# A change to a kernel

A Trainium2 kernel in raw Bass. Each change is traced through the code before it is run; then its result is given, and at the end why.

## The inputs

From the reference program:

~~~python
D_MODEL = 1024
BATCH = 1
SEQ = 512
DEPTH = 1
DEC_BATCH = 8
DEC_SEQ = 1
PAST_LEN = 2048
PAGE_SIZE = 128
H_A = 4
DK_A = 128
DV_A = 128
W_QK_A = H_A * DK_A
W_V_A = H_A * DV_A
C_CONV = 2 * W_QK_A + W_V_A
CONV_W = 4
CHUNK = 64
H_B = 8
HD_B = 64
W_B = H_B * HD_B
MOBA_BLOCK = 256
MOBA_TOPK = 3
Q_BLOCK = 64
ROPE_THETA = 500000.0
ROT_DIM = HD_B // 4
D_FF = 4 * D_MODEL
EPS = 1e-6
SPLIT_SIZES = (C_CONV, W_V_A, H_A, H_A, W_B, W_B, W_B, D_MODEL, D_MODEL)
N_IN = C_CONV + W_V_A + 2 * H_A + 3 * W_B + 2 * D_MODEL
F32 = jnp.float32
kernel_name = 'hybrid_gated_delta_moba_step'
_drawn_inputs = setup_inputs
def setup_inputs(seed: int = 0) -> dict:
    key = jax.random.key(seed)
    keys = jax.random.split(key, 20)
    n_pages = PAST_LEN // PAGE_SIZE
    n_pool = (DEC_BATCH * n_pages * 5) // 4
    def normal(k, shape, scale):
        return jax.random.normal(k, shape, F32) * scale
    def gain(k, shape):
        return 1.0 + normal(k, shape, 0.02)
    perm = jax.random.permutation(keys[4], n_pool)
    page_table = perm[:DEC_BATCH * n_pages].reshape(DEC_BATCH, n_pages).astype(jnp.int32)
    dt = jnp.exp(jax.random.uniform(keys[9], (DEPTH, H_A), F32, math.log(1e-3), math.log(1e-1)))
    return {
        'x_prompt': normal(keys[0], (BATCH, SEQ, D_MODEL), 1.0),
        'x_sample': normal(keys[1], (DEC_BATCH, DEC_SEQ, D_MODEL), 1.0),
        'cache_k': normal(keys[2], (DEPTH, n_pool, PAGE_SIZE, H_B, HD_B), 1.0),
        'cache_v': normal(keys[3], (DEPTH, n_pool, PAGE_SIZE, H_B, HD_B), 1.0),
        'page_table': page_table,
        'state_delta': normal(keys[5], (DEPTH, DEC_BATCH, H_A, DK_A, DV_A), 0.05),
        'state_conv': normal(keys[6], (DEPTH, DEC_BATCH, CONV_W - 1, C_CONV), 1.0),
        'norm1_w': gain(keys[7], (DEPTH, D_MODEL)),
        'w_in': normal(keys[8], (DEPTH, D_MODEL, N_IN), D_MODEL ** -0.5),
        'conv_w': normal(keys[10], (DEPTH, CONV_W, C_CONV), CONV_W ** -0.5),
        'a_log': jnp.log(jax.random.uniform(keys[11], (DEPTH, H_A), F32, 1.0, 16.0)),
        'dt_bias': dt + jnp.log(-jnp.expm1(-dt)),
        'delta_norm_w': gain(keys[12], (DEPTH, DV_A)),
        'w_proj_a': normal(keys[13], (DEPTH, W_V_A, D_MODEL), W_V_A ** -0.5),
        'w_proj_b': normal(keys[14], (DEPTH, W_B, D_MODEL), W_B ** -0.5),
        'w_out': normal(keys[15], (DEPTH, D_MODEL, D_MODEL), D_MODEL ** -0.5),
        'norm2_w': gain(keys[16], (DEPTH, D_MODEL)),
        'w_up': normal(keys[17], (DEPTH, D_MODEL, D_FF), D_MODEL ** -0.5),
        'w_down': normal(keys[18], (DEPTH, D_FF, D_MODEL), D_FF ** -0.5),
        'norm_f_w': gain(keys[19], (D_MODEL,)),
    }
def setup_inputs(seed=0):
    import zlib
    import numpy as np
    out = dict(_drawn_inputs(seed))
    spreads = {}
    factors = {'delta_norm_w': 65.478,
     'norm2_w': 9.353,
     'norm_f_w': 23.397,
     'cache_k': 4.447,
     'cache_v': 4.073}
    for name, (base, spread) in spreads.items():
        noise = np.random.default_rng([zlib.crc32(name.encode()), seed]).standard_normal(out[name].shape)
        drawn = base * np.exp(spread * noise) if base else spread * noise
        out[name] = jnp.asarray(drawn.astype(out[name].dtype))
    for name, factor in factors.items():
        out[name] = (out[name] * factor).astype(out[name].dtype)
    return out
~~~

## The kernel

This version passes the check below. Parts that the changes do not touch are left out, as marked.

~~~python
from contextlib import ExitStack
import numpy as np
import concourse.bass as bass
from concourse import mybir
ALU = mybir.AluOpType
ACT = mybir.ActivationFunctionType
AX = mybir.AxisListType
F32 = mybir.dt.float32
F32R = mybir.dt.float32r
I32 = mybir.dt.int32
U8 = mybir.dt.uint8
P = 128
DM = 1024
SEQ = 512
NS = 8
NT = SEQ + NS
KT = DM // P
# ... lines 18 to 20 left out
HA, DA = 4, 128
CC = 3 * HA * DA
CW = 4
HB, DB = 8, 64
WB = HB * DB
# ... lines 26 to 30 left out
EPS = 1e-6
# ... lines 32 to 35 left out
NA = HB * SEQ // P
# ... lines 37 to 43 left out
U_GATE = N1
U_MERGE = U_GATE + 16
U_OUT = U_MERGE + 8
U_MLP = U_OUT + 8
NU = U_MLP + 64
K_ID, K_ONE, K_TRI, K_CAUS, K_STRICT, K_INCT, K_LT8, K_ROPE = 0, 128, 256, 384, 512, 640, 768, 832
K_PAGE = K_ROPE + 5 * ROT
K_N = K_PAGE + HB
# ... lines 52 to 70 left out
U_C, U_Z, U_TURN = 13, 25, 7
NC12, NWOVEN = U_Z - U_C, N1 - U_C
# ... lines 73 to 84 left out
    for i, at in enumerate(quarters):
        fill[at].append(("gate", 4 + i))
    for name, at in (("sm_prep", 2), ("sm_bcast", 4), ("sm_bc", 4), ("sm_delta", 9), ("sm_osq", 9), ("sm_osum", 10), ("sm_oms", 11),
                     ("sel_turn", 24), ("sel_red", 25), ("sel2_turn", 26), ("select", 27), ("bias", 29), ("lg_bias", 30),
                     ("lg_exp", 30), ("row_sums", 31), ("den", 32), ("den_out", 33), ("sm_oroot", 36), ("sm_on", 37),
                     ("sm_oh", 40), ("sm_onl", 41)):
# ... lines 91 to 97 left out
        at = 33 + 13 * r // 5
# ... lines 99 to 135 left out
def hybrid_step(nc, const_f, const_m, x_prompt, x_sample, cache_k, cache_v, page_table, state_delta, state_conv,
# ... lines 137 to 140 left out
    qb_dram = nc.dram_tensor("qb_dram", [NS, WB], F32, kind="Internal").ap()
# ... lines 142 to 144 left out
    with ExitStack() as ctx:
        pos = [16512]
        def at(name, shape, dt=F32, offset=None):
            size = int(np.prod(shape[1:])) * (1 if dt == U8 else 4)
            if offset is None:
                offset = pos[0]
                pos[0] += (size + 31) // 32 * 32
            return nc.alloc_sbuf_tensor_at(name, shape, dt, offset=offset)
        w_raw = at("w_raw", [P, 4, KT, P])
# ... lines 154 to 167 left out
        cf = at("cf", [P, K_N])
# ... lines 169 to 176 left out
        beta = at("beta", [P, 5, HA])
# ... lines 178 to 200 left out
        sn2 = at("sn2", [P, 64], F32, s_at)
        bd64 = at("bd64", [NS, 64], F32, s_at + 256)
        eg8 = at("eg8", [NS, HA], F32, s_at + 512)
# ... lines 204 to 212 left out
        kq = at("kq", [P, NS * HA, 2])
        sbc = at("sbc", [P, 96])
        dl = at("dl", [P, 32])
        r2 = pos[0]
# ... lines 217 to 223 left out
        bd8 = at("bd8", [NS, NS, P], F32, r2 + 4096)
        pmt = at("pmt", [NS, 2, P], F32, r2 + 8192)
# ... lines 226 to 231 left out
        r1 = pos[0]
# ... lines 233 to 236 left out
        sq_ = [at("sqb0", [P, HA, DA], F32, r1 + 20480), at("sqb1", [P, HA, DA], F32, r1 + 26624)]
        st = at("st", [P, 2, HA, DA], F32, r1 + 22528)
        tm = at("tm", [P, NCH, CC], F32, r1 + 28672)
# ... lines 240 to 246 stand in the diff
        scr = at("scr", [3 * NS, CC], F32, r1 + 70144)
        rtmp = at("rtmp", [P, 2, SEQ], F32, r1 + 28672)
        otmp = at("otmp", [NS, WB], F32, r1 + 32768)
        qt = at("qt", [P, 4, SEQ], F32, r1 + 61568)
        kt = at("kt", [P, 4, SEQ], F32, r1 + 69760)
        d0 = r1 + 61568
        qgt = at("qgt", [P, 2, HA, P], F32, d0)
        Dm = at("Dm", [P, 2, HA, P], F32, d0 + 4096)
# ... lines 255 to 263 stand in the diff
        sqc = at("sqc", [P, 2 * HA, DA], F32, d0 + 16384)
        gate_b = at("gate_b", [P, 8, NT], F32, d0)
        mh = at("mh", [P, KT, NT], F32R, r1)
# ... lines 267 to 277 left out
        def bank(b, n=512, rows=P):
            return ps[0:rows, b * 512:b * 512 + n]
        def unit_ps(b):
            return ps[:, b * 1024 + 256:b * 1024 + 256 + NT]
        ident, ones = cf[:, K_ID:K_ID + P], cf[:, K_ONE:K_ONE + P]
        def sem(name):
            return ctx.enter_context(nc.semaphore(name))
        def bc(ap, shape):
            return ap.broadcast_to(shape)
# ... lines 287 to 291 left out
        w_landed = [sem(f"w_landed{i}") for i in range(4)]
        kv_landed = [sem(f"kv_landed{i}") for i in range(4)]
        a_own, v_own, g_own = sem("a_own"), sem("v_own"), sem("g_own")
        w_split_hi, w_split_lo, unit_done = sem("w_split_hi"), sem("w_split_lo"), sem("unit_done")
        unit_out = sem("unit_out")
        names = """x_squares eps_set x_roots y_ready y_turned ht_turned ht_out xn_ready xh_out xl_out mq_turned mt_out mts_out vn_out rope_k
            k_prod k_red tap_out conv_out th_out silu_out tm_turned tm_out qk_turned qk_out att_sums att_max att_exp pt_turned
            pt_out att_pv onb_h_out onb_l_out sel_turned pv_done sq_out sq_red gu_ready gb_sums
# ... lines 300 to 315 stand in the diff
        once_sem = {engine: sem(f"{engine}_steps") for engine in once}
        once_at = {name: (engine, i) for engine, steps in once.items() for i, name in enumerate(steps)}
        once_done = dict.fromkeys(once, 0)
        def did(name):
            engine, i = once_at[name]
            assert once_done[engine] == i, name
            once_done[engine] += 1
            return once_sem[engine], 1
        def done(name):
            engine, i = once_at[name]
            return once_sem[engine], i + 1
# ... lines 327 to 346 left out
        S_hi, S_lo = w_split_hi, w_split_lo
        def split_high(act, u, base=0):
            s = u % 4
            act.wait_ge(w_landed[s], 32 * (u // 4 + 1) + base * 8)
            if not isinstance(base, int) or base + u >= 2:
                act.wait_ge(unit_done, base + (u - 1))
            act.activation(w_high[:, u % 2], w_raw[:, s], ACT.Copy).then_inc(S_hi, 1)
        def split_low(dve, u, base=0):
            dve.wait_ge(S_hi, base + (u + 1))
            dve.tensor_tensor(w_low[:, u % 2], w_raw[:, u % 4], w_high[:, u % 2].bitcast(F32),
                              ALU.subtract).then_inc(S_lo, 1)
# ... lines 358 to 373 left out
        def turned_half(k, half):
            first = 2048 * (1 - half) + 256 * k
# ... lines 376 to 388 left out
        def _(sp):
# ... lines 390 to 425 left out
            groups = 4
# ... lines 427 to 433 left out
            for n in range(NA):
                if n and n % 2 == 0 and U_C + 5 + n // 2 < U_GATE + 4:
                    load_unit(sp, U_C + 5 + n // 2)
# ... lines 437 to 444 stand in the diff
                    for i in range(2):
                        page = sp.value_load(pt[0:1, bass.ds(b * 16 + value_page(r, i), 1)], min_val=0, max_val=npool - 1)
# ... lines 447 to 449 left out
            for r in range(8):
# ... lines 451 to 454 left out
                for i in range(2):
                    page = sp.value_load(pt[0:1, value_page(r, i):value_page(r, i) + 1], min_val=0, max_val=npool - 1)
                    sp.dma_start(ring[:, r % 4, i, :], cv[bass.ds(page, 1), :, :].rearrange("o l c -> l (o c)"))\
                        .then_inc(kv_landed[r % 4], 16)
            with sp.Fori(1, NS) as b:
# ... lines 460 to 482 stand in the diff
            sp.dma_start(y_sample.rearrange("b s d -> (b s) d"), ys[:]).then_inc(stored, 16)
            sp.wait_ge(S["y_dve"], 2)
            sp.dma_start(y_prompt[0, P:2 * P, :], yy[:, 1]).then_inc(stored, 16)
            sp.wait_ge(stored, 16 * 8)
# ... lines 487 to 489 left out
        def _(g):
# ... lines 491 to 501 left out
            def rotate_keys():
                g.wait_ge(S["mt_out"], 8)
                g.wait_ge(S["rope_k"], 1)
                x = mtqk[:, :, WB:].rearrange("p t (h d) -> p t h d", d=DB)
                tmp = [rtmp[:, i].rearrange("p (t h d) -> p t h d", t=4, d=HALF) for i in range(2)]
                c4 = [bc(rope[:, 0:4, o:o + HALF].rearrange("p t (o d) -> p t o d", o=1), [P, 4, HB, HALF])
                      for o in (0, HALF)]
                rotate(x, c4[0], c4[1], [tmp[0][:, :, 0:8], tmp[0][:, :, 8:16], tmp[1][:, :, 0:8], tmp[1][:, :, 8:16]])\
                    .then_inc(S["rope_k"], 1)
            def rotate_new_key():
                g.wait_ge(S["mts_out"], 8)
                x = mts[:, WB:2 * WB].rearrange("b (h d) -> b h d", d=DB)
                cs = [bc(rope[0:NS, 4:5, o:o + HALF], [NS, HB, HALF]) for o in (0, HALF)]
                rotate(x, cs[0], cs[1], [t[0:NS, :].rearrange("b (h d) -> b h d", d=HALF) for t in (s1, s2, s3, s4)])\
# ... lines 516 to 521 stand in the diff
                behind[taken + 1] = u + 3
                taken += keys_in_unit(u)
            for n in range(NA):
                if n and n % 2 == 0:
                    behind[taken + keys_in_step(n)] = U_C + 2 + n // 2
# ... lines 527 to 538 stand in the diff
                        .then_inc(S["k_prod"], 1)
# ... lines 540 to 543 left out
            for stage, c in delta_order():
                if stage == "turn":
# ... lines 546 to 549 left out
                    g.tensor_tensor(vv, vv, wide(beta[:, c]), ALU.mult).then_inc(S["v_scaled"], 1)
# ... lines 551 to 553 left out
                    g.wait_ge(S["gl_out"], c + 1)
# ... lines 555 to 560 stand in the diff
        @block.scalar
        def _(act):
# ... lines 563 to 589 left out
            def kept_raw(i):
                t, part = divmod(i, 2)
# ... lines 592 to 595 left out
            def turned_out(m):
# ... lines 597 to 599 left out
                src = bank(4 + m % 2).rearrange("p (t c) -> p t c", t=4)
                dst = mtqk[:, :, m * P:(m + 1) * P] if m < 8 else mtv[:, :, (m - 8) * P:(m - 7) * P]
# ... lines 602 to 608 left out
            def head_out(n):
                act.wait_ge(S["qk_turned"], n + 1)
# ... lines 611 to 617 stand in the diff
                    if m >= 2:
                        act.wait_ge(S["mq_turned"], m - 1)
                    A(mq[:, m % 2], mix_ps(u), ACT.Copy).then_inc(unit_out, 1)
                    if kind == "v":
                        act.wait_ge(unit_out, u + 1)
                        A(vnew_s[:, j], mq[:, m % 2, SEQ:NT], ACT.Copy).then_inc(S["vn_out"], 1)
                        act.wait_ge(S["vn_out"], j + 1)
                else:
# ... lines 626 to 633 stand in the diff
                if u == 4:
                    act.wait_ge(S["ht_out"], 10)
                    act.dma_start(ht_dram, ht[:]).then_inc(ht_kept, 16)
                if u == 7:
                    act.wait_ge(*done("ba_out"))
                    A(beta[:], ba[:, :, 0:HA], ACT.Tanh, scale=0.5).then_inc(*did("sig_out"))
# ... lines 640 to 642 left out
                    A(gt[:], gt[:], ACT.Ln, bias=1.0).then_inc(*did("sp_out"))
# ... lines 644 to 649 stand in the diff
                act.wait_ge(unit_done, U_C + m + 1)
                if m >= 2:
                    act.wait_ge(S["tm_turned"], m - 1)
                A(cvr[:, m % 2], woven_ps(m)[:, 0:SEQ], ACT.Copy, scale=fw[:, R_CW + 36 + m:R_CW + 37 + m])\
                    .then_inc(S["tap_out"], 1)
                A(tail[:, m], woven_ps(m)[:, SEQ - 3:NT], ACT.Copy).then_inc(unit_out, 1)
# ... lines 656 to 659 left out
            def z_tanh(m):
                act.wait_ge(unit_done, U_C + m + 1)
                A(zs[:, m - NC12], woven_ps(m), ACT.Tanh, scale=0.5).then_inc(unit_out, 1)
            def turned_probs(n):
                act.wait_ge(S["pt_turned"], n + 1)
                if n >= 2:
                    act.wait_ge(S["att_pv"], n - 1)
                M = (n // HB + 1) * P
# ... lines 668 to 673 stand in the diff
                A(prob[:, n % 2, 0:N], score_bank(n, N), ACT.Exp, bias=nbias[:, n % 3:n % 3 + 1],
                  accum_out=rs[:, n:n + 1]).then_inc(S["att_exp"], 1)
            def attention_high(c):
                act.wait_ge(S["att_turned"], c + 1)
                if c == 0:
# ... lines 679 to 684 stand in the diff
            act.dma_start(k_prompt[0, 0].rearrange("(t p) h d -> p t (h d)", p=P), mtqk[:, :, WB:])\
# ... lines 686 to 693 stand in the diff
                turned_probs(n)
                if n + 1 < NA:
# ... lines 696 to 730 left out
            act.wait_ge(*done("ssr_in"))
            A(qks[:], qks[:], ACT.Sqrt)
            A(sn2[:], sn2[:], ACT.Sqrt).then_inc(*did("ssr_out"))
            attention_high(3)
            act.wait_ge(S["pt_turned"], NA)
# ... lines 736 to 744 stand in the diff
                    load_unit(act, u + 4)
                act.wait_ge(unit_done, u + 1)
                if n == 3:
                    act.wait_ge(*done("sm_kv"))
                A((gate_a if n < 8 else gate_b)[:, n % 8], gate_ps(n), ACT.Tanh, scale=0.5).then_inc(S["gate_out"], 1)
                split_high(act, u + 2)
# ... lines 751 to 754 left out
            for i, (stage, c) in enumerate(delta_order()):
# ... lines 756 to 796 left out
                for what, k in filled[i]:
# ... lines 798 to 812 left out
                    elif what == "tail_out":
                        act.wait_ge(*done(f"tail_turned{k}"))
                        act.wait_ge(S["k_prod"], GROUPS)
                        A(cst[:, 512 * k:512 * k + 512], bank(7, 512, 3 + NS), ACT.Copy).then_inc(*did(f"tail_out{k}"))
# ... lines 817 to 819 left out
                            act.dma_start(sc_sample[0, :, 2, :], cst[3:3 + NS, :]).then_inc(stored_cs, 16)
# ... lines 821 to 830 stand in the diff
            A(onb_h[:, :, SEQ:NT], s4[:, 0:32].rearrange("p (c b) -> p c b", c=4), ACT.Copy).then_inc(*did("os_h"))
            gate(15)
            for j in range(8):
                split_high(act, U_MERGE + j + 2)
                act.wait_ge(S["mix_ready"], j + 1)
                A(mh[:, j], mx_[:], ACT.Copy, scale=0.5).then_inc(S["mh_out"], 1)
# ... lines 837 to 878 left out
        def _(v):
            link = Link(v, v_own)
            TT, TS, STT = v.tensor_tensor, v.tensor_scalar, v.scalar_tensor_tensor
# ... lines 882 to 1009 left out
            def normalise_rows(q_t):
# ... lines 1011 to 1017 left out
                TT(att_n[:].rearrange("p (h d) -> p h d", h=HB), rows_bank.rearrange("p (h d) -> p h d", h=HB),
                   bc(rrs[:].rearrange("p (h o) -> p h o", o=1), [P, HB, DB]), ALU.mult).then_inc(S["att_norm"], 1)
            def maxima(n):
                N = (n // HB + 1) * P
                v.wait_ge(S["att_sums"], n + 1)
                link(TT(score_bank(n)[:, N - P:N], score_bank(n)[:, N - P:N], cf[:, K_CAUS:K_CAUS + P], ALU.add))
                if n >= 3:
# ... lines 1025 to 1036 stand in the diff
                m = (n - 1) // 2
                if n + 2 < NA:
# ... lines 1039 to 1050 left out
                if n == 25:
                    v.wait_ge(unit_out, U_C + NC12)
                    link(v.tensor_copy(xp4[:, :, :, 3], tail[:, :, 3:]))
                    wcv = fw[:, R_CW:R_CW + 48].rearrange("p (i t) -> p t i", t=12)
                    for i in range(CW):
                        link(TT(xp4[:, :, :, i], xp4[:, :, :, i], bc(wcv[:, :, i:i + 1], [P, 12, NS]), ALU.mult))
                    v.tensor_reduce(cvs[:], xp4[:], AX.X, ALU.add).then_inc(*did("sm_conv"))
# ... lines 1058 to 1074 stand in the diff
                    v.tensor_reduce(qks[:, c], sqc[:], AX.X, ALU.add).then_inc(S["sq_red"], 1)
                if h == NORM_AT and q_t >= 1:
                    normalise_rows(q_t - 1)
                if h == TURN_AT and q_t >= 1:
# ... lines 1079 to 1084 stand in the diff
            attention_low(3)
# ... lines 1086 to 1100 left out
                v.tensor_copy(sbc[:], bank(7, 96)).then_inc(*did("sm_bc"))
# ... lines 1102 to 1124 left out
            def reduce_pages():
                for half in range(2):
                    v.wait_ge(S["sel_turned"], half + 1)
                    src = bank(6 + half).rearrange("p (b l) -> p b l", b=4)
# ... lines 1129 to 1134 left out
            def select_blocks():
# ... lines 1136 to 1158 left out
                link(TT(sel[:].rearrange("b (h n) -> b h n", h=HB), sel[:].rearrange("b (h n) -> b h n", h=HB),
# ... lines 1160 to 1166 stand in the diff
                TT(lg[:].rearrange("p b h g -> p (b h g)"), lg[:].rearrange("p b h g -> p (b h g)"),
                   ps[:, 6 * 512:8 * 512], ALU.add).then_inc(*did("lg_biased"))
            def sum_rows():
                v.wait_ge(*done("lg_exp"))
                link(v.tensor_reduce(s1[:], lg[:].rearrange("p b h g -> p (b h) g"), AX.X, ALU.add))
# ... lines 1172 to 1178 stand in the diff
                v.reciprocal(s4[:], bank(7, 64)).then_inc(*did("den_out"))
# ... lines 1180 to 1183 left out
            def head4(ap):
                return ap.rearrange("p (h d) -> p h d", h=HA)
# ... lines 1186 to 1193 left out
            for i, (stage, c) in enumerate(delta_order()):
# ... lines 1195 to 1269 left out
                for what, n in filled[i]:
# ... lines 1271 to 1296 left out
                    elif what == "mask":
# ... lines 1298 to 1324 stand in the diff
            for hh in range(2):
                sl = slice(64 * hh, 64 * hh + 64)
                w_own = s3[sl, :].rearrange("p (b c e) -> p c b e", b=NS, e=2)[:, :, :, hh]
                w_den = s4[sl, :].rearrange("p (b c e) -> p c b e", b=NS, e=2)[:, :, :, hh]
                o4 = s5[sl, :].rearrange("p (c b) -> p c b", c=4)
# ... lines 1330 to 1336 stand in the diff
            TT(onb_l[:, :, SEQ:NT], s4[:, 0:32].rearrange("p (c b) -> p c b", c=4), onb_h[:, :, SEQ:NT].bitcast(F32),
               ALU.subtract).then_inc(*did("os_l"))
            split_low(v, U_MERGE + 1)
            for j in range(8):
                u = U_MERGE + j
                v.wait_ge(unit_done, u + 1)
                v.wait_ge(S["gate_out"], 16)
# ... lines 1344 to 1354 left out
            for j in range(8):
                v.wait_ge(unit_done, U_OUT + j + 1)
                v.wait_ge(ht_landed, 16 * (j + 1))
                TT(ht[:, j], unit_ps((U_OUT + j) % 2), ht[:, j], ALU.add).then_inc(S["h_out"], 1)
                split_low(v, U_OUT + j + 2)
                v.wait_ge(S["sq2_out"], j + 1)
                if j == 0:
                    v.wait_ge(stored, 48)
                    v.tensor_copy(ssum[:], sqh[:, 0]).then_inc(S["ssum_ready"], 1)
                else:
                    v.wait_ge(S["ssum_ready"], j)
                    TT(ssum[:], ssum[:], sqh[:, j % 2], ALU.add).then_inc(S["ssum_ready"], 1)
# ... lines 1367 to 1407 left out
        def _(pe):
            mm, tr = pe.matmul, pe.transpose
# ... lines 1410 to 1426 left out
            def turn_raw(i):
                t, part = divmod(i, 2)
# ... lines 1429 to 1509 left out
            def quarter_unit(i):
                m, part = divmod(i, 4)
# ... lines 1512 to 1520 left out
                first = 2 * part
# ... lines 1522 to 1525 left out
            def gate(n, first=0, last=KT):
                u = U_GATE + n
                if first == 0:
                    pe.wait_ge(S_lo, u + 1)
                    if n < 2:
                        pe.wait_ge(*done(f"z_out{2 + n}"))
                    else:
                        pe.wait_ge(S["gate_out"], n if n < GATES_DELTA else n - 1)
                end = product(pe, u, gate_ps(n), xh[:, first:last], xl[:, first:last], range(first, last),
                              whole=KT, first=first)
                if last == KT:
                    end.then_inc(unit_done, 1)
            def scores(n):
                q_t, h = divmod(n, HB)
                r, N = slice(64 * (h % 2), 64 * (h % 2) + 64), (q_t + 1) * P
                if n >= 2:
# ... lines 1542 to 1549 stand in the diff
                pe.wait_ge(S["att_exp"], n + 1)
                if n >= 1:
                    pe.wait_ge(S["pt_out"], n)
                else:
# ... lines 1554 to 1561 stand in the diff
                    last = tr(bank(6)[:, t * P:(t + 1) * P], prob[:, n % 2, t * P:(t + 1) * P], ident)
                last.then_inc(S["pt_turned"], 1)
            def pv_prompt(n):
                q_t, h = divmod(n, HB)
                pe.wait_ge(S["pt_out"], n + 1)
# ... lines 1567 to 1571 left out
                last.then_inc(S["att_pv"], 1)
            def turn_rows_out(q_t):
                pe.wait_ge(S["att_norm"], q_t + 1)
                pe.wait_ge(S["pt_out"], min(NA, HB * (q_t + 1) + TURN_AT + 1))
# ... lines 1576 to 1588 stand in the diff
                if n + 2 < NA:
                    scores(n + 2)
# ... lines 1591 to 1594 left out
                if n % HB == TURN_AT and n >= HB:
# ... lines 1596 to 1602 stand in the diff
            gate(0, 0, 4)
            pv_prompt(NA - 1)
# ... lines 1605 to 1607 left out
            def turn_tail(k):
                pe.wait_ge(*done(f"tail_out{k - 1}" if k else "sm_oms"))
                for t in range(4):
                    last = tr(ps[0:3 + NS, 7 * 512 + t * P:7 * 512 + (t + 1) * P], tail[:, 4 * k + t, :], ident)
# ... lines 1612 to 1617 stand in the diff
                    .then_inc(*did("sm_bcast"))
            def state_products(b):
                if b == 0:
                    pe.wait_ge(*done("sm_bc"))
                    pe.wait_ge(st_landed, 64)
# ... lines 1623 to 1657 left out
            def turn_values(b):
                pe.wait_ge(S["vb_masked"], b + 1)
                if b == 0:
                    pe.wait_ge(*done("den_out"))
                for c in range(4):
                    last = mm(bank(7)[:, 4 * b + c:4 * b + c + 1], vb[:, c * P:(c + 1) * P],
                              cf[:, K_ONE:K_ONE + 1], start=True, stop=True, skip_group_check=True)
                last.then_inc(S["vb_turned"], 1)
            def value_round(n):
                b, part = divmod(n, 4)
# ... lines 1668 to 1690 left out
            for i, (stage, c) in enumerate(delta_order()):
# ... lines 1692 to 1695 left out
                def part(i):
# ... lines 1697 to 1759 left out
                for what, k in filled[i]:
# ... lines 1761 to 1780 left out
                    elif what == "turn_values":
# ... lines 1782 to 1815 stand in the diff
                pe.wait_ge(S_lo, u + 1)
                if j == 1:
                    pe.wait_ge(S["gate_out"], 16)
                elif j >= 2:
                    pe.wait_ge(S["mix_ready"], j - 1)
# ... lines 1821 to 1894 left out
~~~

## The check

Each version is built for the chip and then run in the instruction-level simulator with its race detector on. The run must end, and the outputs must be finite and agree with the reference within bounds. A version can fail by a data race, a semaphore race, a deadlock, NaN or inf, wrong values, a read of memory that it has not written, or a refusal by the build. The simulator fills memory that was never written with NaN and refuses most reads of bytes that still belong to an earlier tile.

## Change 1, to the kernel above

~~~diff
--- before.py
+++ after.py
@@ -240,7 +240,8 @@
         xin = at("xin", [P, 5, DM], F32, r1 + 28672)
         wr = at("wr", [R_N, P], F32, r1 + 28672 + 20480)
         yn = at("yn", [P, 5, DM], F32, r1 + 28672 + 20480 + 512)
-        state = at("state", [P, NS * HA, DA], F32, r1 + 36864)
+        state = at("state", [P, NS * HA, DA], F32, r2)
+        dbc = at("dbc", [P, DA, NS * HA], F32, r2 + 16640)
         zs = at("zs", [P, 4, NT], F32, r1 + 53248)
         mts = at("mts", [NS, 3 * WB], F32, r1 + 53248)
         mq = at("mq", [P, 2, NT], F32, r1 + 77952)
@@ -255,9 +256,6 @@
         Em = at("Em", [P, 2, HA, P], F32, d0 + 8192)
         An = at("An", [P, 2, HA, P], F32, d0 + 12288)
         qkt = at("qkt", [P, 2, HA, P], F32, d0 + 16384)
-        bd = at("bd", [32, 32, DA], F32, r1 + 20480)
-        dlt = at("dlt", [32, DA], F32, d0 + 16640)
-        knt = at("knt", [32, DA], F32, d0 + 17152)
         sts = at("sts", [P, 4, HA, DA], F32, ht_at + 4 * NT * 4)
         sts6 = at("sts6", [P, HA, DA], F32, rb_at)
         sts7 = at("sts7", [P, HA, DA], F32, ht_at + 3 * NT * 4)
@@ -300,16 +298,16 @@
             dec_in dec_n dec_t gl_in gl_out q_scaled qg_scaled k_scaled k_ready q_turned qt_out qg_turned
             qgt_out ktr_turned kt_out kk_sums an_ready qk_sums qkt_ready d_ready e_turned e_out lv_q0 lv_q1 lv_q_out0 lv_q_out1
             lv_e0 lv_e1 lv_e_out0 lv_e_out1 lv_d0 lv_d1 lv_d_out0 lv_d_out1 wt_sums wt_out vn_sums vn_new o_sums s_sums s_out osq_out on_ms on_root
-            on_ready on_turned on_gated ona_h_out ona_l_out sm_t1 sm_outer sm_outer_out gate_out mix_ready
+            on_ready on_turned on_gated ona_h_out ona_l_out bd_out sd_out gate_out mix_ready
             mh_out ml_out h_out sq2_out ssum_ready hx_h hx_l rel_out relsq_out uu_ready uh_out ul_out yt_turned
             hw_out yf_sums yf_root yf_inv ys_out ys_done y_act y_dve v_scaled vb_masked vb_turned att_norm att_turned""".split()
         S = {n: sem(n) for n in names}
         once = {
             "vector": """fw_out scr_out masks_out rope_q ba_out sp_in gate_ready gc_out own_out sm_conv z_out0 sm_silu z_out1
-                sm_bd z_out2 sm_ms z_out3 ssr_in sm_kq sm_bc sm_dlt sm_oms sel_red bias_ready lg_biased row_sums den_out
-                sm_on sm_onl sm_decay sm_bdo os_ready os_l inv_ready""".split(),
+                z_out2 z_out3 sm_ms ssr_in sm_kq sm_bc sm_dlt sm_oms sel_red bias_ready lg_biased row_sums den_out
+                sm_on sm_onl os_ready os_l inv_ready""".split(),
             "scalar": """sig_out sp_out egc_out sm_eg sm_tanh sm_sq ssr_out sm_osq tail_out0 tail_out1 tail_out2
-                lg_exp own_exp sm_oroot sm_oh sm_t1o os_h""".split(),
+                lg_exp own_exp sm_oroot sm_oh os_h""".split(),
             "tensor": """fw_turned scr_turned ba_turned gc_sums sm_sums sm_bcast sm_kv sm_osum
                 tail_turned0 tail_turned1 tail_turned2 sel2_turned bias_sums den_sums ss_sums""".split(),
         }
@@ -437,8 +435,18 @@
                 for g in range(groups, groups + keys_in_step(n)):
                     key_group(g)
                 groups += keys_in_step(n)
+            def old_states():
+                sp.wait_ge(S["pt_turned"], NA)
+                sp.wait_ge(S["att_pv"], NA)
+                sp.wait_ge(S["tm_turned"], NC12)
+                sp.wait_ge(S["att_turned"], 4)
+                for dst, first, last in ((sts[:], 0, 4), (st[:], 4, 6), (sts6[:], 6, 7), (sts7[:], 7, 8)):
+                    dst = dst.rearrange("p b h e -> p (b h) e") if last - first > 1 else dst
+                    sp.dma_start(dst, state_delta[0, first:last].rearrange("b h d e -> d (b h) e")).then_inc(st_landed, 16)
             for g in range(groups, GROUPS):
                 key_group(g)
+                if g == groups + 1:
+                    old_states()
             def value_groups(b):
                 for r in range(8):
                     sp.wait_ge(S["pv_done"], b * 8 + (r - 3))
@@ -460,23 +468,38 @@
                 value_groups(b)
             for u in range(U_MERGE, U_MLP):
                 load_unit(sp, u)
-                if u == U_MERGE + 4:
-                    sp.wait_ge(S["sm_outer_out"], 8)
-                    sp.dma_start(sd_sample[0].rearrange("b h d e -> d (b h) e"), state[:]).then_inc(stored, 16)
+                if u == U_MERGE:
+                    sp.wait_ge(*done("sm_dlt"))
+                    sp.wait_ge(qb_landed, 16)
+                    sp.wait_ge(qb_rest, 16)
+                    sp.dma_start(qb_dram.rearrange("b c -> (b c)").rearrange("(e n) -> e n", e=DA), dl[:]).then_inc(qb_kept, 16)
+                if u == U_OUT + 4:
+                    sp.wait_ge(unit_done, U_OUT)
+                    sp.wait_ge(qb_kept, 32)
+                    sp.dma_start(state[:], state_delta[0].rearrange("b h d e -> d (b h) e")).then_inc(st_landed, 16)
+                    sp.dma_start(dbc[:].rearrange("p e n -> p (e n)"),
+                                 bc(qb_dram.rearrange("(o b) c -> o (b c)", o=1), [P, NS * WB])).then_inc(st_landed, 16)
                 if u >= U_OUT:
                     j = u - U_OUT
                     sp.wait_ge(S["mix_ready"], j + 1)
                     sp.dma_start(ht[:, j], ht_dram[:, j]).then_inc(ht_landed, 16)
-            with sp.Fori(0, 4) as g:
+            def load_mlp(i, first, up, down):
+                sp.wait_ge(S_lo, first + (U_MLP + i - 3))
+                for half in range(2):
+                    if i < 8:
+                        src = w_up[0][512 * half:512 * half + 512, up(i * P, P)]
+                    else:
+                        src = w_down[0][down(512 * half, 512), (i - 8) * P:(i - 7) * P]
+                    sp.dma_start(w_raw[:, (U_MLP + i) % 4, 4 * half:4 * half + 4, :],
+                                 src.rearrange("(k p) m -> p k m", p=P)).then_inc(w_landed[(U_MLP + i) % 4], 16)
+            for i in range(16):
+                load_mlp(i, 0, lambda at, n: slice(at, at + n), lambda at, n: slice(at, at + n))
+                if i == 10:
+                    sp.wait_ge(S["sd_out"], 8)
+                    sp.dma_start(sd_sample[0].rearrange("b h d e -> d (b h) e"), state[:]).then_inc(stored, 16)
+            with sp.Fori(1, 4) as g:
                 for i in range(16):
-                    sp.wait_ge(S_lo, g * 16 + (U_MLP + i - 3))
-                    for half in range(2):
-                        if i < 8:
-                            src = w_up[0][512 * half:512 * half + 512, bass.ds(g * 1024 + i * P, P)]
-                        else:
-                            src = w_down[0][bass.ds(g * 1024 + 512 * half, 512), (i - 8) * P:(i - 7) * P]
-                        sp.dma_start(w_raw[:, (U_MLP + i) % 4, 4 * half:4 * half + 4, :],
-                                     src.rearrange("(k p) m -> p k m", p=P)).then_inc(w_landed[(U_MLP + i) % 4], 16)
+                    load_mlp(i, g * 16, lambda at, n: bass.ds(g * 1024 + at, n), lambda at, n: bass.ds(g * 1024 + at, n))
             sp.wait_ge(S["y_dve"], 1)
             sp.dma_start(y_prompt[0, 3 * P:4 * P, :], yy[:, 3]).then_inc(stored, 16)
             sp.wait_ge(S["ys_done"], 1)
@@ -516,6 +539,15 @@
                     .then_inc(S["rope_k"], 1)
                 g.wait_ge(S["rope_k"], 3)
                 g.tensor_tensor(otmp[:], mts[:, 0:WB], mts[:, WB:2 * WB], ALU.mult).then_inc(S["rope_k"], 1)
+            def new_row_factors():
+                g.wait_ge(*done("sm_eg"))
+                g.wait_ge(*done("gate_ready"))
+                eye3 = bc(cf[0:NS, K_ID:K_ID + NS].rearrange("r (b o) -> r b o", o=1), [NS, NS, HA])
+                g.tensor_tensor(bd64[:, 0:32].rearrange("r (b h) -> r b h", b=NS),
+                                bc(eg8[:].rearrange("r (o h) -> r o h", o=1), [NS, NS, HA]), eye3, ALU.mult)\
+                    .then_inc(S["bd_out"], 1)
+                g.tensor_tensor(bd64[:, 32:64].rearrange("r (b h) -> r b h", b=NS),
+                                bc(beta[0:NS, 4:5, :], [NS, NS, HA]), eye3, ALU.mult).then_inc(S["bd_out"], 1)
             behind = {}
             taken = 0
             for u in range(U_C):
@@ -527,12 +559,16 @@
                 taken += keys_in_step(n)
             for b in range(NS):
                 for r in range(8):
+                    if b * 8 + r == 0:
+                        g.wait_ge(S["rope_k"], 1)
+                    if b * 8 + r == 6:
+                        rotate_keys()
                     if b * 8 + r == 8:
                         g.wait_ge(qb_rest, 16)
-                        rotate_keys()
-                    if b * 8 + r == 10:
                         rotate_new_key()
-                    if b * 8 + r in behind and b:
+                    if b * 8 + r == 44:
+                        new_row_factors()
+                    if b * 8 + r in behind:
                         g.wait_ge(S_lo, behind[b * 8 + r])
                     g.wait_ge(kv_landed[r % 4], b * 64 + 32 * (r // 4 + 1))
                     g.tensor_tensor(ring[:, r % 4], ring[:, r % 4], bc(qb[:, b:b + 1, :], [P, 2, WB]), ALU.mult)\
@@ -555,6 +591,14 @@
                     link(g.tensor_tensor(q, k, wide(glx[:, c, HA:]), ALU.mult))
                     g.wait_ge(S["ktr_turned"], c + 1)
                     g.tensor_tensor(k, k, wide(ckb[:, c]), ALU.mult).then_inc(S["k_ready"], 1)
+            g.wait_ge(st_landed, 96)
+            for i in range(8):
+                part = slice(4 * i, 4 * i + 4)
+                outer = dbc[:].rearrange("p e n -> p n e")[:, part]
+                g.tensor_tensor(state[:, part], state[:, part],
+                                bc(sbc[:, part].rearrange("p (n o) -> p n o", o=1), [P, HA, DA]), ALU.mult)
+                link(g.tensor_tensor(outer, outer, bc(kq[:, part, 0:1], [P, HA, DA]), ALU.mult))
+                g.tensor_tensor(state[:, part], state[:, part], outer, ALU.add).then_inc(S["sd_out"], 1)
             g.wait_ge(S["ys_out"], 1)
             g.wait_ge(S["yf_inv"], 2)
             g.tensor_tensor(ys[:], ys[:], bc(rstd[0:NS, 4:5], [NS, DM]), ALU.mult).then_inc(S["ys_done"], 1)
@@ -611,7 +655,10 @@
                 A((qt if n < 4 else kt)[:, n % 4], bank(7), ACT.Copy, scale=ATT_SCALE if n < 4 else 1.0)\
                     .then_inc(S["qk_out"], 1)
             for u, (kind, j, _) in enumerate(UNITS1[:U_C]):
-                split_high(act, u + 2)
+                if u == 12:
+                    head_out(5)
+                else:
+                    split_high(act, u + 2)
                 act.wait_ge(unit_done, u + 1)
                 if kind in "qkv":
                     m = m_of[u]
@@ -626,8 +673,6 @@
                     A(baf[:], unit_ps(u % 2)[0:8, :], ACT.Copy).then_inc(unit_out, 1)
                 if u - 1 in m_of:
                     turned_out(m_of[u - 1])
-                if u == 12:
-                    head_out(5)
                 if u < 5:
                     kept_raw(2 * u)
                     kept_raw(2 * u + 1)
@@ -644,6 +689,7 @@
                 if U_TURN <= u:
                     head_out(u - U_TURN + u // 12)
                 if u == 12:
+                    split_high(act, 14)
                     act.wait_ge(*done("gc_out"))
                     A(egc[:], gc[:], ACT.Exp).then_inc(*did("egc_out"))
             def conv_taps(m):
@@ -668,6 +714,8 @@
                 A(probt[:, n % 2, 0:M], bank(6, M), ACT.Copy).then_inc(S["pt_out"], 1)
             def exp_scores(n):
                 N = (n // HB + 1) * P
+                if n == 0:
+                    act.wait_ge(ht_kept, 16)
                 act.wait_ge(S["att_max"], n + 1)
                 if n >= 2:
                     act.wait_ge(S["pt_turned"], n - 1)
@@ -679,6 +727,7 @@
                     act.wait_ge(stored_kv, 64)
                 A(onb_h[:, :, c * P:(c + 1) * P], turn_bank.rearrange("p (t c) -> p t c", t=4),
                   ACT.Copy).then_inc(S["onb_h_out"], 1)
+            exp_scores(0)
             turned_out(11)
             head_out(7)
             act.wait_ge(S["rope_k"], 3)
@@ -686,8 +735,6 @@
                 .then_inc(stored_kv, 16)
             act.dma_start(k_sample[0].rearrange("b s h d -> (b s) (h d)"), mts[:, WB:2 * WB])\
                 .then_inc(stored_kv, 16)
-            act.wait_ge(ht_kept, 16)
-            exp_scores(0)
             for n in range(NA):
                 q_t, h = divmod(n, HB)
                 m = (n - 1) // 2
@@ -736,9 +783,6 @@
             act.wait_ge(S["att_pv"], NA)
             act.wait_ge(S["tm_turned"], NC12)
             act.wait_ge(S["att_turned"], 4)
-            for dst, first, last in ((sts[:], 0, 4), (st[:], 4, 6), (sts6[:], 6, 7), (sts7[:], 7, 8)):
-                dst = dst.rearrange("p b h e -> p (b h) e") if last - first > 1 else dst
-                act.dma_start(dst, state_delta[0, first:last].rearrange("b h d e -> d (b h) e")).then_inc(st_landed, 16)
             def gate(n):
                 u = U_GATE + n
                 if n < 12:
@@ -821,10 +865,6 @@
             act.wait_ge(S["s_out"], NCH)
             act.dma_start(sd_prompt[0, 0].rearrange("h d e -> d h e"), st[:, NCH % 2]).then_inc(stored, 16)
             act.wait_ge(S["ona_l_out"], NCH)
-            act.dma_start(state[:], state_delta[0].rearrange("b h d e -> d (b h) e")).then_inc(st_landed, 16)
-            act.wait_ge(S["sm_t1"], 2)
-            link(A(dlt[:], bank(4, DA, 32), ACT.Copy))
-            A(knt[:], bank(5, DA, 32), ACT.Copy).then_inc(*did("sm_t1o"))
             for n in range(9, 15):
                 gate(n)
             act.wait_ge(*done("os_ready"))
@@ -1025,12 +1065,12 @@
                     v.wait_ge(S["att_exp"], n - 2)
                 v.tensor_reduce(nbias[:, n % 3:n % 3 + 1], score_bank(n, N), AX.X, ALU.max, negate=True)\
                     .then_inc(S["att_max"], 1)
+            maxima(0)
             v.wait_ge(S["mq_turned"], 12)
             v.tensor_copy(mts[:, 11 * P:12 * P], bank(6, P, NS)).then_inc(S["mts_out"], 1)
             v.wait_ge(S["rope_k"], 4)
             v.tensor_reduce(own[:], otmp[:].rearrange("b (h d) -> b h d", d=DB), AX.X, ALU.add)\
                 .then_inc(*did("own_out"))
-            maxima(0)
             maxima(1)
             for n in range(NA):
                 q_t, h = divmod(n, HB)
@@ -1058,17 +1098,6 @@
                 if n == 27:
                     v.wait_ge(*done("sm_tanh"))
                     STT(cvs[:], xp4[:, :, :, 0], 1.0, cvs[:], ALU.add, ALU.mult).then_inc(*did("sm_silu"))
-                if n == 29:
-                    v.wait_ge(*done("sm_eg"))
-                    eye = cf[0:NS, K_ID:K_ID + NS]
-                    eye3 = bc(eye.rearrange("r (b o) -> r b o", o=1), [NS, NS, HA])
-                    link(TT(bd64[:, 0:32].rearrange("r (b h) -> r b h", b=NS),
-                            bc(eg8[:].rearrange("r (o h) -> r o h", o=1), [NS, NS, HA]), eye3, ALU.mult))
-                    TT(bd64[:, 32:64].rearrange("r (b h) -> r b h", b=NS),
-                       bc(beta[0:NS, 4:5, :], [NS, NS, HA]), eye3, ALU.mult).then_inc(*did("sm_bd"))
-                if n == 30:
-                    v.wait_ge(*done("sm_sums"))
-                    TS(sn2[:], bank(6, 64), EPS, None, ALU.add).then_inc(*did("sm_ms"))
                 if n >= 25 and n % 2:
                     c = (n - 25) // 2
                     v.wait_ge(S["sq_out"], c + 1)
@@ -1079,6 +1108,8 @@
                     attention_low(q_t - 1)
             split_low(v, U_GATE + 1)
             z_silu(NWOVEN - 1)
+            v.wait_ge(*done("sm_sums"))
+            TS(sn2[:], bank(4, 64), EPS, None, ALU.add).then_inc(*did("sm_ms"))
             v.wait_ge(S["sq_red"], NCH)
             TS(qks[:], qks[:], EPS, None, ALU.add).then_inc(*did("ssr_in"))
             normalise_rows(3)
@@ -1160,7 +1191,7 @@
                         bc(s2[0:NS, 0:HB].rearrange("b (h o) -> b h o", o=1), [NS, HB, NBLK]), ALU.subtract))
                 link(v.tensor_copy(pair[:, 0], bc(sel[:].rearrange("b (n o) -> b n o", o=1), [NS, 64, 2])))
                 link(TT(own[:], own[:], s2[0:NS, 0:HB], ALU.subtract))
-                TT(bd8[:], bc(pmt[:, 0:1, :], [NS, NS, P]), bc(eye.rearrange("r (b o) -> r b o", o=1), [NS, NS, P]),
+                TT(bd8[:], bc(pmt[:, 0:1, :], [NS, NS, P]), bc(cf[0:NS, K_ID:K_ID + NS].rearrange("r (b o) -> r b o", o=1), [NS, NS, P]),
                    ALU.mult).then_inc(*did("bias_ready"))
             def bias_scores():
                 v.wait_ge(*done("bias_sums"))
@@ -1172,7 +1203,7 @@
                 v.wait_ge(*done("own_exp"))
                 TT(s2[0:NS, :].rearrange("r (b h) -> r b h", b=NS),
                    bc(own[:].rearrange("r (o h) -> r o h", o=1), [NS, NS, HB]),
-                   bc(eye.rearrange("r (b o) -> r b o", o=1), [NS, NS, HB]), ALU.mult).then_inc(*did("row_sums"))
+                   bc(cf[0:NS, K_ID:K_ID + NS].rearrange("r (b o) -> r b o", o=1), [NS, NS, HB]), ALU.mult).then_inc(*did("row_sums"))
             def denominators():
                 v.wait_ge(*done("den_sums"))
                 link(v.tensor_copy(s3[:], bank(7, 128)[:, 64:128]))
@@ -1298,27 +1329,12 @@
                         mask_values(n)
             mask_values(5)
             split_low(v, U_GATE + 10)
-            v.wait_ge(st_landed, 80)
-            TT(state[:], state[:], bc(sbc[:, 0:32].rearrange("p (n o) -> p n o", o=1), [P, 32, DA]), ALU.mult)\
-                .then_inc(*did("sm_decay"))
             split_low(v, U_GATE + 11)
-            v.wait_ge(*done("sm_t1o"))
-            v.wait_ge(stored, 32)
-            TT(bd[:], bc(dlt[:].rearrange("r (o e) -> r o e", o=1), [32, 32, DA]),
-               bc(cf[0:32, K_ID:K_ID + 32].rearrange("r (n o) -> r n o", o=1), [32, 32, DA]), ALU.mult)\
-                .then_inc(*did("sm_bdo"))
+            split_low(v, U_GATE + 12)
             mask_values(6)
-            split_low(v, U_GATE + 12)
-            split_low(v, U_GATE + 13)
+            for u in range(U_GATE + 13, U_GATE + 17):
+                split_low(v, u)
             mask_values(7)
-            for n in range(8):
-                v.wait_ge(S["sm_outer"], n + 1)
-                if n == 0:
-                    v.wait_ge(*done("sm_decay"))
-                TT(state[:, 4 * n:4 * n + 4], state[:, 4 * n:4 * n + 4], head4(bank(4 + n % 2)), ALU.add)\
-                    .then_inc(S["sm_outer_out"], 1)
-            split_low(v, U_GATE + 14)
-            split_low(v, U_GATE + 15)
             v.wait_ge(S["vb_turned"], NS)
             link(v.tensor_copy(o_s[:].rearrange("p c b -> p b c"), bank(7, 4 * NS).rearrange("p (b c) -> p b c", c=4)))
             v.wait_ge(S["vn_out"], 4)
@@ -1330,7 +1346,6 @@
                 link(TT(o4, w_own, vnew_s[sl], ALU.mult))
                 link(TT(o4, o4, o_s[sl], ALU.add))
                 link(TT(s6[sl, :].rearrange("p (c b) -> p c b", c=4), o4, w_den, ALU.mult))
-            split_low(v, U_GATE + 16)
             v.wait_ge(v_own, link.n)
             v.tensor_copy(s4[:, 0:32], s6[:]).then_inc(*did("os_ready"))
             v.wait_ge(*done("os_h"))
@@ -1542,8 +1557,8 @@
                     pe.wait_ge(S["att_exp"], n - 1)
                 if n < 2:
                     pe.wait_ge(S["mt_out"], 11 + n)
-                if n == 0:
-                    pe.wait_ge(S["qk_out"], 8)
+                if n < HB:
+                    pe.wait_ge(S["qk_out"], 5 + n // 2)
                 mm(score_bank(n, N), qt[r, h // 2, q_t * P:(q_t + 1) * P], kt[r, h // 2, 0:N], start=True, stop=True)\
                     .then_inc(S["att_sums"], 1)
             def turn_probs(n):
@@ -1554,8 +1569,6 @@
                     pe.wait_ge(S["mts_out"], 12)
                 if n % HB == TURN_AT + 1 and n >= HB:
                     pe.wait_ge(S["onb_l_out"], n // HB)
-                if n == NA - 1:
-                    pe.wait_ge(*done("sm_ms"))
                 if n >= 4 and n % 2 == 0:
                     pe.wait_ge(S["tm_out"], min(NC12, n // 2 - 1))
                 for t in range(n // HB + 1):
@@ -1576,13 +1589,13 @@
                 turn4(6, [att_n[:, t * P:(t + 1) * P] for t in range(4)]).then_inc(S["att_turned"], 1)
             def sum_new_rows():
                 pe.wait_ge(*done("sm_sq"))
-                pe.wait_ge(S["pt_out"], 31)
-                mm(bank(6, 64), ones, sn2[:], start=True, stop=True).then_inc(*did("sm_sums"))
+                pe.wait_ge(S["att_exp"], NA - 1)
+                mm(bank(4, 64), ones, sn2[:], start=True, stop=True).then_inc(*did("sm_sums"))
             quarter_unit(0)
             quarter_unit(1)
+            scores(0)
             turn_moba(11)
             turn_moba_heads(7)
-            scores(0)
             scores(1)
             for n in range(NA):
                 turn_probs(n)
@@ -1596,7 +1609,7 @@
                     turn_rows_out(n // HB - 1)
                 if n % 2 and 3 <= n <= 2 * NC12 + 1:
                     turn_conv((n - 3) // 2)
-                if n == 30:
+                if n == NA - 1:
                     sum_new_rows()
                 if n + 1 < 2 * NWOVEN:
                     quarter_unit(2 * n + 3)
@@ -1612,6 +1625,7 @@
                 last.then_inc(*did(f"tail_turned{k}"))
             def spread_factors():
                 pe.wait_ge(S["att_norm"], 4)
+                pe.wait_ge(S["bd_out"], 2)
                 mm(bank(7, 64), cf[0:NS, K_ONE:K_ONE + P], bd64[:], start=True, stop=True, skip_group_check=True)
                 pe.wait_ge(*done("sm_kq"))
                 mm(bank(7, 96)[:, 64:96], ones, so[:], start=True, stop=True, skip_group_check=True)\
@@ -1782,34 +1796,25 @@
                         turn_values(k)
             value_round(23)
             pe.wait_ge(S["on_gated"], NCH)
-            tr(bank(4, P, 32), dl[:], ident).then_inc(S["sm_t1"], 1)
-            tr(bank(5, P, 32), kq[:, :, 0], ident).then_inc(S["sm_t1"], 1)
             gate(9)
             value_round(24)
             turn_values(5)
             value_round(25)
             gate(10)
             value_round(26)
+            gate(11)
             value_round(27)
-            gate(11)
+            gate(12)
             turn_values(6)
             value_round(28)
+            gate(13)
             value_round(29)
-            gate(12)
+            gate(14)
             value_round(30)
             value_round(31)
-            pe.wait_ge(*done("sm_bdo"))
-            pe.wait_ge(*done("sm_t1o"))
-            for n in range(8):
-                if n >= 2:
-                    pe.wait_ge(S["sm_outer_out"], n - 1)
-                mm(bank(4 + n % 2), knt[:], bd[:, 4 * n:4 * n + 4, :].rearrange("r n e -> r (n e)"), start=True, stop=True)\
-                    .then_inc(S["sm_outer"], 1)
-                if n == 3:
-                    turn_values(7)
-                gate(13, n, n + 1)
-            gate(14)
-            gate(15)
+            gate(15, 0, 4)
+            turn_values(7)
+            gate(15, 4, 8)
             pe.wait_ge(*done("os_l"))
             for j in range(8):
                 u, b = U_MERGE + j, 2 * (1 - j % 2)
~~~

### Trace

1. The hunks in order.
- `state` moves to r2; new `dbc` at r2+16640; `bd`, `dlt`, `knt` go.
- Semaphores: `bd_out`, `sd_out` come; `sm_t1`, `sm_outer`, `sm_outer_out` and four once-steps go; `sm_ms` follows `z_out3`.
- sync: `old_states` after key group `groups + 1`; the `sd_sample` store leaves `U_MERGE + 4` for MLP load 10 (`stored`); `dl` goes through `qb_dram` into `dbc`; `state` loads at `U_OUT + 4`; the first MLP pass is unrolled.
- gpsimd: `rotate_keys` at group 6, `new_row_factors` at 44, `behind` for b = 0 too, the state update at the end.
- scalar: `head_out(5)`, `split_high(14)`, `exp_scores(0)` move; the state loads and `dlt`/`knt` go.
- vector: `maxima(0)` earlier, `bd64` work gone, `sm_ms` from bank 4, the outer-product tail and its `stored` 32 wait gone.
- tensor: `scores` waits per head, `sum_new_rows` to bank 4, outer products gone, gates reordered.

2. `scores(n)`: does `5 + n // 2` cover the key head? Heads 0-3 fill `qt`, 4-7 fill `kt`. n=0 reads `kt[:, 0]`, head 4, count 5; n=2 needs 6; n=6 needs 8. Later n follow on the same queue. The counts match.

3. Early `exp_scores(0)`: is there a cycle? tensor issues `scores(0)` before `turn_moba(11)` and waits `mt_out` 11, given by `turned_out(10)` at u=12. vector now runs `maxima(0)` before the `mq_turned` 12 wait, so `att_max` 1 needs no `turned_out(11)`. The `ht_kept` wait moved into `exp_scores` for n == 0. No cycle here.

4. `split_high(14)` follows `head_out(5)` and `head_out(6)`. Unit 13 was split at u=11 and does not need it. `keys_in_unit` is left out, so the `behind` values for groups 1 to 5 cannot be formed; nothing printed shows a stall.

5. `sum_new_rows` on bank 4: the wait `att_exp` >= 31 means step 30's scores have been read. vector reads the bank at `sm_ms`, after `z_out3` and before `ssr_in`, which agrees with the once list. The next writer of bank 4 lies in left-out delta lines. vector issues `normalise_rows(3)` later, so `att_norm` 4 follows `sm_ms`.

6. `new_row_factors`: `bd64` is read by `spread_factors` after `bd_out` 2; `eg8` and `beta` are covered by `sm_eg` and `gate_ready`. Its operands lie in SBUF, legal for gpsimd. How many groups precede the attention loop's end is left out.

7. `old_states` loses scalar's queue order. It waits `pt_turned` NA, `att_pv` NA, `tm_turned` 12 and `att_turned` 4; the last follows `att_norm` 4 and therefore `ssr_in`. The waits that freed the destinations are still covered.

8. Data of the new update: `dl` is [128, 32], 4096 floats, the size of `qb_dram` (8 x 512). `(e n) -> e n` then a flat broadcast gives `dbc[p, e, n] = dl[e, n]`. Reuse of `qb_dram` waits `qb_landed` and `qb_rest`; the reader waits `qb_kept` 32. The Trainium skill on DMA says a full completion increment means the data has landed, so this order holds. `st_landed` is 64 + 32 = 96, which gpsimd awaits. The first product into `state` has no semaphore of its own, but it precedes a linked instruction on every core's FIFO. What r2 held is left out.

9. Gates: vector runs `split_low` U_GATE+13 to +16 before `mask_values(7)`. The last needs `split_high(U_GATE+16)`, done by scalar's `gate(14)`, so tensor's gate 14 must not need mask 7. It stands before `turn_values(7)`. sync's load of U_MERGE needs `pv_done` 60, from rounds up to 29, before gate 14. `gate(15, 0, 4)` needs `S_lo` U_GATE+16, from `split_low(U_GATE+15)`. This section drains.

10. `stored`: who else counted on the moved store? The unchanged vector code at the first U_OUT unit has
`v.wait_ge(stored, 48)` before `v.tensor_copy(ssum[:], sqh[:, 0])`.
Three stores must be complete there. The final `sp.wait_ge(stored, 16 * 8)` counts eight. Printed ones are y_prompt block 3, `y_sample`, y_prompt block 1, `sd_prompt` and `sd_sample`; two more y_prompt blocks, 0 and 2, must be stored as well. If each is one DMA on `stored`, that is seven, leaving one other.

11. How many of these can precede U_OUT j=0? Output blocks come after the MLP. `sd_prompt` comes earlier, and the one other can. The deleted `v.wait_ge(stored, 32)` guarded `bd` at r1+20480, which covered `st` at r1+22528, the source of `sd_prompt`; so 32 meant exactly `sd_prompt` plus one more. The third, making 48, was `sd_sample` at `U_MERGE + 4`.

12. Does `sd_sample` still arrive in time? It is now issued after `load_mlp(10, ...)`, which waits `S_lo` >= U_MLP + 10 - 3 = U_MLP + 7. vector at j=0 has issued `split_low(U_OUT + 2)`, so `S_lo` is U_OUT + 3, and it stops at `stored` 48 with the value at 32. The next split, `split_low(U_OUT + 3)`, is in trip j=1 behind that wait. U_MLP is U_OUT + 8, so sync needs U_OUT + 15.

13. Could sync get around it? If `load_unit` waits as `load_mlp` does, it needs `S_lo` >= u - 3: U_OUT+6 needs U_OUT+3 and passes; U_OUT+7 needs U_OUT+4 and stops. Even without that, MLP load 7 needs U_MLP+4. gpsimd's update itself can finish: its loads go at U_OUT+4, after `unit_done` U_OUT. The store alone is unreachable, since sync waits for vector's splits and vector waits for sync's store. `ssum_ready` and everything after it stop too.

14. The rest: `load_mlp` with g from 1 keeps its counts 16 g + U_MLP + i - 3, and its slices match the old ones at g = 0. In the printed lines, uses of `eye` became `cf` slices.

15. Weighing: the data movement and the reordered gates close. The stale `stored` 48 wait against the store moved behind MLP load 10 forms a cycle on every schedule. The one reservation is the left-out stores: a third early one would satisfy 48, though the old 32 wait argues for exactly two. The forecast is that the run stops in the first U_OUT unit with vector and sync waiting for each other.

Verdict before the run: it deadlocks (chance of passing: 14 in 100).

### Result

The version deadlocked.

~~~text
DeadlockException: Deadlock detected!
simulate(): machine quiescent with 9 timeline(s) still parked — deadlock:
  Core 0: DVE waits for SP, SP waits for DVE.
  The program has branches, so an instruction said to be still to come may never run.
  Core 0: DVE is stuck at I-5905 (TensorCopy, kernel.py:1378): stored (Sem108) is 32 and must be >= 48. SP I-2830 (DMACopy, kernel.py:499) would add 16, but comes 25 instructions after I-2792, where SP is stuck; 5 more instructions would add to it.
  Core 0: SP is stuck at I-2792 (DMACopy, kernel.py:344): w_split_lo (Sem130) is 56 and must be >= 57. DVE I-5912 (TensorTensor, kernel.py:354) would add 1, but comes 4 instructions after I-5905, where DVE is stuck; 36 more instructions would add to it.
  Core 0: PL is stuck at I-3329 (EventSemaphore, just before kernel.py:604): ys_out (Sem242) is 0 and must be >= 1. ACT I-4618 (Activation, kernel.py:908) would add 1, but comes 181 instructions after I-4285, where ACT is stuck.
  Core 0: PE is stuck at I-10721 (EventSemaphore, just before kernel.py:363): w_split_lo (Sem130) is 56 and must be >= 57. DVE I-5912 (TensorTensor, kernel.py:354) would add 1, but comes 4 instructions after I-5905, where DVE is stuck; 36 more instructions would add to it.
  Core 0: ACT is stuck at I-4285 (Activation, kernel.py:882): h_out (Sem227) is 1 and must be >= 2. DVE I-
~~~

## Trying a fix

Steps 10 to 13 found it: DVE holds `stored` at 32 against 48, and SP needs `w_split_lo` 57, which is U_OUT + 4, before it can reach the moved `sd_sample` store. The wait must count only the two stores already issued: 32, the value removed from the `bd` guard.

~~~diff
--- before.py
+++ after.py
@@ -1375,5 +1375,5 @@
                 v.wait_ge(S["sq2_out"], j + 1)
                 if j == 0:
-                    v.wait_ge(stored, 48)
+                    v.wait_ge(stored, 32)
                     v.tensor_copy(ssum[:], sqh[:, 0]).then_inc(S["ssum_ready"], 1)
                 else:
~~~

The message shows `stored` already at 32, so DVE passes and SP receives its splits. The `sd_sample` increment is ordered after this wait through `S_lo`, and two early stores plus six later ones give the final eight. The risk is a second fault hidden behind the stop: left-out MLP tiles may overlap `state` or `dbc` at r2, and the update in `dbc` has not yet been checked. A pass is more likely than not. Chance of passing: 77 in 100.

The patched version passed the check.

The pass confirms that the stop is gone and that no second fault hid behind it in the simulator; the patched version was not run on a chip. The patch cures the fault: the wait still covers the two early stores and gives up no part of change 1. The place of `ssum` and one of the two early stores are in left-out lines, so that `ssum` need not wait for the `sd_sample` store, which now reads `state` at r2, rests on the passed check and not on printed code. The `ssum` wait could also stand earlier, where the `bd` guard stood. The forecast's overlap at r2 was a guess at left-out lines.

## Why change 1 failed

The deciding rule comes from the code: a wait cannot count an increment whose issuer first needs later work of the waiter. Before change 1 the same wait was safe, because the `sd_sample` store stood at `u == U_MERGE + 4`, ahead of any split that vector makes after the wait. With the lower count that store's increment is not counted, and it is ordered after the wait, so it does not race.

A chip would hang as well: the cycle consists of semaphore waits in the program itself.

The trace in hindsight. The forecast was right. Steps 10 to 12 decided it: the wait needs three early stores, two come, and the third waits on vector's later splits.

Step 11's "exactly `sd_prompt` plus one more" was inferred from a deleted wait; the value in the message settles the count at two. Step 13 assumed that `load_unit` waits as `load_mlp` does; the place where sync stops fits that. Steps 4, 5 and 8 leaned on left-out lines for the unit maps, bank 4's users and r2's contents; the patched version keeps those parts and passed the same check. Step 8's "What r2 held is left out" is only partly true: `bd8` at r2 + 4096 and `pmt` at r2 + 8192 are printed and lie under the new `state`, so their last uses should have been compared with the load at `U_OUT + 4`.

To carry over. When a change moves an instruction that increments a shared counting semaphore, recount every remaining wait on that counter, and check that no wait that needs the moved increment stands before work that the moved instruction's issuer now needs from the waiting engine.
